# A change to a kernel

A Trainium2 kernel in Tile. Each change is traced through the code before it is run; then its result is given, and at the end why.

## The inputs

From the reference program:

~~~python
D_MODEL = 1024
BATCH = 1
SEQ = 512
DEPTH = 1
SB_HEADS = 8
SB_HEAD_DIM = 64
SB_WIDTH = SB_HEADS * SB_HEAD_DIM
MLA_HEADS = 8
MLA_NOPE_DIM = 64
MLA_ROPE_DIM = 32
MLA_V_DIM = 64
MLA_Q_RANK = 384
MLA_KV_RANK = 256
MLA_QK_DIM = MLA_NOPE_DIM + MLA_ROPE_DIM
MLA_WIDTH = MLA_HEADS * MLA_V_DIM
ROPE_THETA = 10000.0
Q_BLOCK = 128
N_GROUPS = 4
EXPERTS_PER_GROUP = 8
N_EXPERTS = N_GROUPS * EXPERTS_PER_GROUP
TOP_K_IN_GROUP = 2
D_EXPERT = 256
DEEPNORM_ALPHA = (2.0 * DEPTH) ** 0.25
DEEPNORM_BETA = (8.0 * DEPTH) ** -0.25
LN_EPS = 1e-5
RMS_EPS = 1e-6
IN_SPLITS = (SB_WIDTH, SB_WIDTH, SB_WIDTH, MLA_Q_RANK, MLA_KV_RANK, MLA_ROPE_DIM, D_MODEL, D_MODEL)
IN_COLS = sum(IN_SPLITS)
N_MOD = 6
kernel_name = "hybrid_sb_mla_hmoe_deepnorm_adaln"
~~~

The reference program's inputs, by name, type and shape:

~~~text
x: float32 [1, 512, 1024]
c: float32 [1, 1024]
positions: int32 [1, 512]
w_ada: float32 [1, 1024, 6144]
b_ada: float32 [1, 6144]
w_in: float32 [1, 1024, 4256]
mla_q_norm_g: float32 [1, 384]
w_q_up: float32 [1, 384, 768]
mla_kv_norm_g: float32 [1, 256]
w_kv_up: float32 [1, 256, 1024]
w_branch_sb: float32 [1, 512, 1024]
w_branch_mla: float32 [1, 512, 1024]
w_out: float32 [1, 1024, 1024]
ln1_g: float32 [1, 1024]
ln1_b: float32 [1, 1024]
w_router_group: float32 [1, 1024, 4]
b_router_group: float32 [1, 4]
w_router_expert: float32 [1, 1024, 32]
b_router_expert: float32 [1, 32]
w_exp_gate: float32 [1, 32, 1024, 256]
w_exp_up: float32 [1, 32, 1024, 256]
w_exp_down: float32 [1, 32, 256, 1024]
ln2_g: float32 [1, 1024]
ln2_b: float32 [1, 1024]
~~~

## The kernel

This version passes the check below. Parts that the changes do not touch are left out, as marked.

~~~python
import math
from collections import deque
from contextlib import ExitStack
import concourse.bass as bass
import concourse.tile as tile
from concourse import mybir
from concourse.bass import ds
from concourse.masks import make_identity
from concourse._compat import with_exitstack
F32 = mybir.dt.float32
F32R = mybir.dt.float32r
BF16 = mybir.dt.bfloat16
# ... lines 13 to 19 left out
P = 128
D = 1024
S = 512
NT = S // P
KD = D // P
H = 8
HP = H // 2
# ... lines 27 to 29 left out
NSLOT = 2 * S
# ... lines 31 to 45 left out
C_Q, C_K, C_V, C_QD, C_KVD, C_KR, C_G = 0, 512, 1024, 1536, 1920, 2176, 2208
@with_exitstack
def tile_layer(ctx: ExitStack, tc: tile.TileContext, x, c, positions, w_ada, b_ada, w_in, mla_q_norm_g, w_q_up,
               mla_kv_norm_g, w_kv_up, w_branch_sb, w_branch_mla, w_out, ln1_g, ln1_b, w_router_group,
# ... lines 50 to 52 left out
    PE, ACT, DVE, POOL, SP = nc.tensor, nc.scalar, nc.vector, nc.gpsimd, nc.sync
    def gran(tag, shape, dtype=F32, name=None):
        return mp.tile([P] + shape, dtype, name=name or tag, tag=tag, bufs=1)
# ... lines 56 to 62 left out
    def tmp(tag, shape, dtype=F32, name=None):
        return mp.tile([P] + shape, dtype, name=name or tag, tag=tag, bufs=2)
    x2 = x[0]
    wada = w_ada[0]
    win = w_in[0]
    cp = ctx.enter_context(tc.tile_pool(name="cp", bufs=1))
    mp = ctx.enter_context(tc.tile_pool(name="mp", bufs=1))
# ... lines 70 to 79 left out
    identb = cp.tile([P, P], BF16, name="identb")
    DVE.tensor_copy(identb, ident)
    msk_sb = cp.tile([P, P], BF16, name="msk_sb")
    POOL.memset(msk_sb, 0.0)
    POOL.affine_select(msk_sb, msk_sb, [[-1, P]], ALU.is_gt, NEG, base=0, channel_multiplier=1)
# ... lines 85 to 89 left out
    POOL.affine_select(triu, triu, [[1, P]], ALU.is_gt, 0.0, base=0, channel_multiplier=-1)
# ... lines 91 to 106 left out
    Ys = dr.tile([NY, D], F32, name="Ys")
    zero = [(u.row + P, (u.ntl - 1) * P) for u in (pairs + quads)[:-1]]
    zero += [(quads[-1].row, P * quads[-1].ntl)] + [(lo, P) for lo in range(YO, NY, P)]
    def zero_fill(n):
        for lo, m in zero[:n]:
            to = Ys[lo:lo + m, :].rearrange("r (h n) -> (r h) n", h=2).rearrange("(p a) n -> p a n", a=max(1, m // 64))
            SP.dma_start(to, zt[0:min(P, 2 * m)].unsqueeze(1).to_broadcast([min(P, 2 * m), max(1, m // 64), 512]))
        del zero[:n]
    crow = ring("sc")[0:8, 0:P]
    SP.dma_start(crow, c.rearrange("b (k p) -> (b k) p", p=P))
    vrow = ring("sc")[0:53, 0:P]
    ACT.dma_start(vrow[0:48], b_ada.rearrange("b (k p) -> (b k) p", p=P))
    ACT.dma_start(vrow[48:51], mla_q_norm_g.rearrange("b (k p) -> (b k) p", p=P))
# ... lines 120 to 131 stand in the diff
    ps_ = ps.__enter__()
    def pt(tag, bufs, name):
        return ps_.tile([P, 512], F32, tag=tag, bufs=bufs, name=name)
    xcs, adas, w1s = {}, {}, {}
    def load_x(j, n=1):
        t = tmp("al", [NT, P], F32, "xc") if n == 1 else gran({2: "W1", 4: "W0"}[n], [NT, n * P], F32, "xc")
        SP.dma_start(t, x2[:, j * P:(j + n) * P].rearrange("(t p) d -> p t d", p=P))
        for i in range(n):
            xcs[j + i] = t[:, :, i * P:(i + 1) * P]
    def load_ada(j):
        n = 1 if j < 2 else 2
        if n == 1:
            t = gran(f"G{j}", [2, KD, P], F32, "ada")
            adas[j] = [t[:, b] for b in range(2)]
        else:
            adas[j] = [gran(g, [KD, 2 * P], F32, "ada") for g in {2: ("R4", "R5"), 4: ("G2", "G3"), 6: ("Q0", "Q1")}[j]]
        for b in range(2):
            SP.dma_start(adas[j][b], wada[:, b * D + j * P:b * D + (j + n) * P].rearrange("(k p) n -> p k n", p=P))
    def load_w1(j):
        t = tmp("raw", [2, 384], F32, "w1")
        SP.dma_start(t, win[j * P:(j + 1) * P, 0:2 * 512].rearrange("p (b n) -> p b n", b=2)[:, :, 0:384])
# ... lines 153 to 163 left out
    pcm = pt("m", 1, "pcm")
    PE.transpose(pcm[:, 0:8], crow, ident[:8, :8])
    rtx = cp.tile([P, 1280], F32, name="rtx")
    rt2 = rtx[:, 512:1280]
    cact = rt2[:, 0:256].rearrange("p (k n) -> p k n", n=32)
    brow = rt2[:, 256:768]
    DVE.tensor_copy(cact, pcm[:, 0:8].unsqueeze(2).to_broadcast([P, KD, 32]))
    bcol = cp.tile([P, 53], F32, name="bcol")
    s1c = cp.tile([P, KD], F32, name="s1c")
    sh1c = cp.tile([P, KD], F32, name="sh1c")
    def mod_rows(j):
        n = adas[j][0].shape[2]
        pm = pt("m", 1, f"pm{j}")
# ... lines 177 to 186 left out
    def mod_cols(j):
        pc = pt("av", 1, f"pc{j}")
        for b in range(2):
            PE.matmul(pc[:, b:b + 1], mods[j][b], sel, start=True, stop=True)
        DVE.tensor_scalar(sh1c[:, j:j + 1], pc[:, 0:1], bcol[:, j:j + 1], None, ALU.add)
        DVE.tensor_scalar(s1c[:, j:j + 1], pc[:, 1:2], 1.0, bcol[:, KD + j:KD + j + 1], ALU.add, ALU.add)
    def x_tr(j):
        px = pt("m", 1, f"px{j}")
# ... lines 195 to 197 left out
    def make_u(j, px=None):
        px = px or x_tr(j)
        ACT.activation(part(uh, j), px, AF.Identity, bias=sh1c[:, j:j + 1], scale=s1c[:, j:j + 1])
        uf = tmp("be", [S], F32, "uf")
        DVE.tensor_scalar(uf, px, s1c[:, j:j + 1], sh1c[:, j:j + 1], ALU.mult, ALU.add)
        DVE.tensor_tensor(part(ul, j), uf, part(uh, j).bitcast(F32), ALU.subtract)
    def split_w1(j):
        hi = tmp("whi", [768], F32R, "w1h")
        lo = tmp("wlo", [768], F32R, "w1l")
        w = w1s[j].rearrange("p b n -> p (b n)")
        ACT.copy(hi, w)
        DVE.tensor_tensor(lo, w, hi.bitcast(F32), ALU.subtract)
        return hi, lo
    raws = {}
# ... lines 212 to 216 left out
    class Queue:
        def __init__(self):
            self.items, self.at, self.gen = [], 0, None
        def add(self, *a):
            self.items.append(Item(*a))
# ... lines 222 to 231 left out
        def pull(self, n):
            while n > 0:
                if self.gen is None:
                    if self.at >= len(self.items):
                        return
                    self.ahead(self.at)
                    self.gen = self.items[self.at].run(self.items[self.at].w)
                try:
                    next(self.gen)
                    n -= 1
                except StopIteration:
                    self.items[self.at].done = True
                    self.at += 1
                    self.gen = None
        def until(self, name):
            while any(not it.done and it.name == name for it in self.items):
                self.pull(1)
        def drain(self):
            while self.at < len(self.items):
                self.pull(1)
    fq = Queue()
    def raw_load(key, parts):
        def load():
            if key in raws:
                return
            t = tmp("raw", [KD, 256], F32)
            for lo, n, src in parts:
                SP.dma_start(t[:, :, lo:lo + n], src.rearrange("(k p) n -> p k n", p=P))
            raws[key] = t
        return load
    def split_cols(key, off):
        def split():
            w = raws[key][:, :, off:off + P]
            hi = tmp("whi", [KD, P], F32R, "whi")
            lo = tmp("wlo", [KD, P], F32R, "wlo")
            ACT.copy(hi, w)
            DVE.tensor_tensor(lo, w, hi.bitcast(F32), ALU.subtract)
            return hi, lo
        return split
    def mm_run(evac, nk, rh, rl):
        def run(w):
            a = pt("fil", 2, "acc")
            for k in range(nk):
                for n, (w_, u_) in enumerate(((w[0], rh), (w[0], rl), (w[1], rh))):
                    PE.matmul(a, w_[:, k, :], part(u_, k), start=(k == 0 and n == 0), stop=(k == nk - 1 and n == 2))
                yield
            evac(a)
        return run
    def win_item(name, key, off, parts, evac):
        fq.add(name, raw_load(key, parts), split_cols(key, off), mm_run(evac, KD, uh, ul))
    qk3 = [(0, P, win[:, 384:512]), (P, P, win[:, 896:1024])]
    win_item("q3", "qk3", 0, qk3, lambda a: evac_q(a, 3))
    win_item("k3", "qk3", P, qk3, lambda a: ACT.copy(kT[:, 3, :], a))
    def evac_v(i):
        def f(a):
            vt = tmp("al", [S], F32, "vt")
            ACT.copy(vt, a)
            pv = pt("t", 2, "pv")
            for t in range(NT):
                PE.transpose(pv[:, t * P:(t + 1) * P], vt[:, t * P:(t + 1) * P], ident)
            DVE.tensor_copy(vsb[:, :, i * P:(i + 1) * P], pv.rearrange("p (t n) -> p t n", t=NT))
        return f
    for i in range(4):
        win_item("v", f"v{i // 2}", (i % 2) * P, [(0, 256, win[:, C_V + (i // 2) * 256:C_V + (i // 2) * 256 + 256])], evac_v(i))
    px0 = pt("t", 2, "px0")
# ... lines 297 to 299 left out
    pvt = pt("av", 1, "pvt")
    PE.transpose(pvt[:, 0:53], vrow, ident[:53, :53])
    DVE.tensor_copy(bcol, pvt[:, 0:53])
    mod_cols(0)
    make_u(0, px0)
    acc = [pt(t, 2, f"acc{n}") for n, t in enumerate(["fil", "fil", "z", "z", "t", "t"])]
    hl = split_w1(0)
    mod_rows(1)
    for j in range(KD):
# ... lines 309 to 314 left out
        if j + 1 < KD:
            mod_cols(j + 1)
            make_u(j + 1)
            nhl = split_w1(j + 1)
        if j == KD - 1:
            fq.ahead(0, 1)
        for m in range(6):
            for n, (w_, u_) in enumerate(((hl[0], uh), (hl[0], ul), (hl[1], uh))):
                PE.matmul(acc[m], w_[:, m * P:(m + 1) * P], part(u_, j), start=(j == 0 and n == 0), stop=(j == KD - 1 and n == 2))
        if j + 1 < KD:
            hl = nhl
# ... lines 326 to 337 stand in the diff
    posi = gran("W0", [S], I32, "posi")
    SP.dma_start(posi, positions.partition_broadcast(P) if len(positions.shape) == 1 else positions[0].partition_broadcast(P))
    ang = gran("G0", [S], F32, "ang")
    nn = gran("G1", [S], F32, "nn")
    tm = gran("G2", [S], F32, "tm")
    POOL.tensor_copy(ang, posi)
    POOL.tensor_scalar(ang, ang, rc[:, 0:1], None, ALU.mult)
    POOL.tensor_scalar(nn, ang, 1.0 / TWO_PI, rc[:, 3:4], ALU.mult, ALU.add)
    POOL.tensor_scalar(nn, nn, MAGIC, None, ALU.add)
    POOL.tensor_scalar(nn, nn, MAGIC, None, ALU.subtract)
    POOL.tensor_scalar(tm, nn, C1, None, ALU.mult)
    POOL.tensor_tensor(ang, ang, tm, ALU.subtract)
    POOL.tensor_scalar(tm, nn, C2, None, ALU.mult)
# ... lines 351 to 357 stand in the diff
    def load_ra(half, k):
        def f():
            t = tmp("raw", [4, 512], F32, "ra")
            SP.dma_start(t, wada[k * P:(k + 1) * P, 2 * D + half * 2048:2 * D + (half + 1) * 2048].rearrange("p (g n) -> p g n", g=4))
            ra[half, k] = t
        return f
    macc = {}
# ... lines 365 to 371 stand in the diff
            for g in range(0, 4, 2):
                o, v = macc[half][:, g:g + 2, :], ra[half, k][:, g:g + 2, :]
                if k == 0:
                    DVE.tensor_scalar(o, v, cact[:, k, 0:1], None, ALU.mult)
                else:
                    DVE.scalar_tensor_tensor(o, v, cact[:, k, 0:1], o, ALU.mult, ALU.add)
            if k == KD - 1:
                prow = pt("m", 1, f"prow{half}")
                for g in range(4):
                    PE.matmul(prow[32 * g:32 * g + 32, :], onesf[:, 0:32], macc[half][:, g, :], start=True, stop=True)
                r = tmp("al", [512], F32, "rrow")
                DVE.tensor_tensor(r, prow, brow, ALU.add)
                for g in range(4):
# ... lines 385 to 403 stand in the diff
                sumq[i // 3] = pt("m", 1, f"sum{i}")
                PE.matmul(sumq[i // 3], onesf, sqt, start=True, stop=True)
                rms_scale(i // 3)
        return f
    epsr = cp.tile([P, 2], F32, name="epsr")
    POOL.memset(epsr[:, 0:1], RMS_EPS)
    POOL.memset(epsr[:, 1:2], LN_EPS)
    def rms_scale(which):
        r = tmp("be", [S], F32, "rs")
# ... lines 413 to 423 stand in the diff
        ACT.copy(hi, ext)
        DVE.tensor_tensor(lo_, ext, hi.bitcast(F32), ALU.subtract)
        return hi, lo_
    def evac_kr(a):
        krt = tmp("be", [S], F32, "krt")
# ... lines 429 to 439 stand in the diff
        fq.until("v")
# ... lines 441 to 451 stand in the diff
        if i == 0:
            wTs[h] = gran(f"W{h % 2}", [NT, S], F32, "wT")
        px = pt("t", 2, "px")
        for kt in range(i + 1):
# ... lines 456 to 461 stand in the diff
        def flush():
            h, i, w = pend.popleft()
            trans(h, i, w)
            if h % 2 and i == NT - 1:
                attn_out(h // 2, v, oh, ol)
        credit = 0.0
        for h, i in steps:
            if before is not None and i == 0:
                before(h)
            pend.append((h, i, score(h, i)))
            credit += npull
            k = int(credit)
            credit -= k
            fq.pull(k)
            while len(pend) > lag:
# ... lines 477 to 487 stand in the diff
        ACT.activation(be[:, 0:W], z[:, 0:W], AF.Sigmoid, scale=0.125)
        sc = ring("sc")
        POOL.memset(sc[:, W - 1:W], 1.0)
        DVE.tensor_tensor_scan(sc[:, 0:W - 1][:, ::-1], al[:, 1:W][:, ::-1], al[:, 1:W][:, ::-1], 1.0, ALU.mult, ALU.bypass)
        w = ring("w")
        POOL.tensor_tensor(w[:, 0:W], be[:, 0:W], sc[:, 0:W], ALU.mult)
# ... lines 494 to 539 stand in the diff
            if hp not in rq:
                t = tmp("raw", [3, 2, P], F32, "rq")
                for k in range(3):
                    SP.dma_start(t[:, k, :, 0:96],
                                 w_q_up[0][k * P:(k + 1) * P, hp * 192:(hp + 1) * 192].rearrange("p (h n) -> p h n", h=2))
                rq[hp] = t
        return f
    def split_q(h):
        def f():
            t = rq[h // 2]
            if h % 2 == 0:
                POOL.tensor_copy(t[:, :, :, 96:112], t[:, :, :, 80:96])
                POOL.tensor_copy(t[:, :, :, 112:128], t[:, :, :, 64:80])
            hi = tmp("whi", [3, P], F32R, "whi")
            lo = tmp("wlo", [3, P], F32R, "wlo")
            ACT.copy(hi, t[:, :, h % 2, :])
            DVE.tensor_tensor(lo, t[:, :, h % 2, :], hi.bitcast(F32), ALU.subtract)
            return hi, lo
# ... lines 558 to 564 stand in the diff
            DVE.tensor_tensor(tq[64:96], a[96:128], rtab[96:128], ALU.mult)
            POOL.tensor_tensor(q_[64:96], q_[64:96], tq[64:96], ALU.add)
        return f
    for h in range(H):
        fq.add(f"qu{h}", load_rq(h // 2), split_q(h), mm_run(evac_qu(h), 3, dqh, dql))
    def branch(wb, oh, ol, evac, name):
        rb = {}
        def load(cc):
            def f():
                if cc not in rb:
                    t = tmp("raw", [4, 256], F32, "rb")
                    SP.dma_start(t, wb[0][:, cc * 256:(cc + 1) * 256].rearrange("(k p) n -> p k n", p=P))
                    rb[cc] = t
            return f
        def split(m):
            def f():
                w = rb[m // 2][:, :, (m % 2) * P:(m % 2) * P + P]
                hi = tmp("whi", [4, P], F32R, "whi")
                lo = tmp("wlo", [4, P], F32R, "wlo")
                ACT.copy(hi, w)
                DVE.tensor_tensor(lo, w, hi.bitcast(F32), ALU.subtract)
                return hi, lo
            return f
# ... lines 588 to 599 stand in the diff
        DVE.tensor_scalar(st[:, 1:2], st[:, 0:1], -MLA_SCALE, None, ALU.mult)
        w = ring("w")
        ACT.activation(w[:, 0:W], z[:, 0:W], AF.Exp, scale=MLA_SCALE, bias=st[:, 1:2], accum_out=st[:, 2:3])
# ... lines 603 to 615 stand in the diff
        for n in range(2):
            lo = slice(n * 2 * P, (n + 1) * 2 * P)
            DVE.tensor_tensor(mixl[n][:, m, :], g0[:, lo], part(mixh, m)[:, lo].bitcast(F32), ALU.subtract)
    branch(w_branch_mla, omh, oml, evac_mix, "ymla")
    xr = [gran(t, [2, D], F32, f"xr_{t}") for t in ("B0", "B1")]
    gate = gran("Q0", [2, D], F32, "gate")
    gate1, gate2 = gate[:, 0, :], gate[:, 1, :]
    mvec = modd.rearrange("(v r) n -> v (r n)", r=2)
    for n in range(2):
        SP.dma_start(xr[n], x2[n * 256:(n + 1) * 256, :].rearrange("(t p) d -> p t d", p=P))
# ... lines 626 to 628 left out
    for n, v in enumerate((ln1_g[0], ln1_b[0], mvec[1], mvec[2])):
# ... lines 630 to 634 left out
    wr = rt2[:, 0:320].rearrange("p (k n) -> p k n", n=40)
    wg = rt2[:, 320:640].rearrange("p (k n) -> p k n", n=40)
    br, cs0, cs1 = rt2[:, 640:680], rt2[:, 680:720], rt2[:, 720:760]
# ... lines 638 to 641 left out
    for n, v in enumerate((ln1_g[0], ln1_b[0], mvec[1], mvec[2])):
# ... lines 643 to 649 left out
    def router_consts():
        pv = pt("m", 1, "pvr")
# ... lines 652 to 658 left out
        DVE.tensor_tensor(wg, wr, vr[:, 0, :].unsqueeze(2).to_broadcast([P, KD, 40]), ALU.mult)
        pc = pt("m", 1, "pcr")
        for k in range(KD):
            PE.matmul(pc[:, 0:40], onesf, wg[:, k, :], start=(k == 0), stop=(k == KD - 1))
        for k in range(KD):
            PE.matmul(pc[:, 64:104], vr[:, 1, k:k + 1].to_broadcast([P, P]), wr[:, k, :], start=(k == 0), stop=(k == KD - 1))
        DVE.tensor_copy(cs0, pc[:, 0:40])
        DVE.tensor_tensor(cs1, pc[:, 64:104], br, ALU.add)
    xhd = dr.tile([S, D], F32, name="xhd")
    xnd = dr.tile([S // 2, D], F32, name="xnd")
    wo = {}
    wtag = {(0, 0): ("W0", "W1"), (0, 1): ("RB",), (1, 0): ("Q1", "G2"), (1, 1): ("RB",)}
    def load_wo(nh, kh):
        def f():
            t = tmp("raw", [4, 512], F32, "rwo")
            SP.dma_start(t, w_out[0][kh * 512:(kh + 1) * 512, nh * 512:(nh + 1) * 512].rearrange("(k p) n -> p k n", p=P))
            raws["wo", nh, kh] = t
        return f
    def split_wo(nh, kh):
        t = raws["wo", nh, kh]
        tags = wtag[nh, kh]
        if len(tags) == 1:
            w8 = gran(tags[0], [KD, 512], F32R, "wo")
            hi, lo = w8[:, 0:4, :], w8[:, 4:8, :]
        else:
            hi, lo = (gran(g, [4, 512], F32R, "wo") for g in tags)
        for k in range(4):
            if nh:
                DVE.tensor_tensor(t[:, k, :], t[:, k, :], gate1[:, 512:1024], ALU.mult)
            ACT.copy(hi[:, k, :], t[:, k, :])
            DVE.tensor_tensor(lo[:, k, :], t[:, k, :], hi[:, k, :].bitcast(F32), ALU.subtract)
        wo[nh, kh] = (hi, lo)
# ... lines 691 to 699 left out
    def mm_o(a, t, k, nh, first, last):
        hi, lo = wo[nh, k // 4]
        mh, ml = mixh[:, k, t * P:(t + 1) * P], mixl[t // 2][:, k, (t % 2) * P:(t % 2 + 1) * P]
        for n, (u_, w_) in enumerate(((mh, hi), (ml, hi), (mh, lo))):
            PE.matmul(a, u_, w_[:, k % 4, :], start=first and n == 0, stop=last and n == 2)
    u2 = {}
    ew = {}
    etags = ["B2", "B3", "G3", "G0", "G1", "W0", "raw", "raw", "R4", "R5", "W1", "B0", "Q1", "G2", "B1"]
# ... lines 708 to 710 left out
    for u in units:
        u.g0 = len(grans)
# ... lines 713 to 716 left out
    def gran_tile(i):
        sl = i % NG
        if sl not in egran:
            egran[sl] = (tmp if etags[sl] == "raw" else gran)(etags[sl], [2 * D], F32, f"ex{sl}")
        return egran[sl]
    gval = {}
    def load_gran(i, eng=None):
# ... lines 724 to 729 left out
        if eng is not None:
            if ("n", e) not in gval:
                gval["n", e] = SP.value_load(cni[0:1, e:e + 1], min_val=0, max_val=S)
            kw = dict(cond=gval["n", e] > 0)
        if e < NF:
            wsel = lambda w_, k: w_[0, e].rearrange("(p k) f -> p k f", k=k)
        else:
# ... lines 737 to 739 left out
            wsel = lambda w_, k: w_[0][ds(er, 1)].rearrange("a (p k) f -> (a p) k f", k=k)
        if q < 2:
            t = egran[sl].rearrange("p (s k f) -> p s k f", s=2, k=4)
            for s_, w_ in enumerate((w_exp_gate, w_exp_up)):
                SP.dma_start(t[:, s_], wsel(w_, KD)[:, 4 * q:4 * q + 4, :], **kw)
# ... lines 745 to 748 left out
    for nh, kh in ((0, 0), (0, 1), (1, 0), (1, 1)):
        fq.add("wo", load_wo(nh, kh), lambda: 0, lambda w: iter(()))
    fq.until("ymla")
    for nh, kh in ((0, 0), (0, 1)):
        load_wo(nh, kh)() if ("wo", nh, kh) not in raws else None
        split_wo(nh, kh)
    a4 = [pt(t, 2, f"o{n}") for n, t in enumerate(("z", "z", "t", "t"))]
# ... lines 756 to 758 left out
    for k in range(KD):
        if k == 4:
            split_wo(1, 0)
            lng1 = gran("W1", [2, D], F32, "lng1")
# ... lines 763 to 765 left out
            for n, v in enumerate((ln1_g, ln1_b)):
# ... lines 767 to 776 left out
    rtab_s = identb.bitcast(F32)[0:32, 32:64]
    for lo, us in ((0, pairs), (16, quads[0:3]), (28, quads[3:4])):
# ... lines 779 to 781 left out
    POOL.iota(iot, [[1, P]], base=0, channel_multiplier=0, allow_small_or_imprecise_dtypes=True)
    pcol = cp.tile([P, 1], F32, name="pcol")
    POOL.iota(pcol, [[0, 1]], base=0, channel_multiplier=1, allow_small_or_imprecise_dtypes=True)
    kc = cp.tile([P, 36], F32, name="kc")
    for o, v in ((kc[:, 0:32], iot[:, 0:32]), (kc[:, 32:33], pcol)):
        POOL.tensor_scalar(o, v, -32768.0, float(NF) * 32768.0, ALU.mult, ALU.add)
        POOL.tensor_scalar(o, o, 0.0, None, ALU.max)
        POOL.tensor_tensor(o, o, v, ALU.subtract)
# ... lines 790 to 801 left out
    prk = pt("av", 1, "prk")
# ... lines 803 to 811 left out
    def norm1_out(t):
        r = xr[t // 2][:, t % 2, :]
        m = mv[:, t, :]
        v = tmp("wlo", [D], F32, "xh")
# ... lines 816 to 825 left out
    def affine_t(dst, src, tag, name):
        for hh in range(2):
            px = pt(tag, 2, name)
# ... lines 829 to 837 left out
    def route_half(t, hh):
        r = xr[t // 2][:, t % 2, :]
        if hh == 0:
            vTs[t] = tmp("whi", [KD, P], F32, "vT")
            pls[t] = pt("t", 2, "pl")
        px = pt("z", 2, "pu")
# ... lines 844 to 847 left out
        ACT.copy(vTs[t][:, 4 * hh + 2:4 * hh + 4, :], pv[:, 2:4])
        for k in range(4 * hh, 4 * hh + 4):
            PE.matmul(pls[t][:, 0:40], vTs[t][:, k, :], wg[:, k, :], start=(k == 0), stop=(k == KD - 1))
    def route(t):
# ... lines 852 to 858 left out
        DVE.tensor_tensor(el, el, ixf[:, t, 0:4].unsqueeze(2).to_broadcast([P, 4, 8]), ALU.add)
# ... lines 860 to 868 left out
    ah = {t: pt("fil", 2, "oh") for t in range(2)}
# ... lines 870 to 872 left out
    for t in range(NT):
        a = ah[t] if t < 2 else pt("fil", 2, "oh")
# ... lines 875 to 906 left out
    with tc.manual_schedule(engines={mybir.EngineType.DVE}):
# ... lines 908 to 910 left out
        DVE.tensor_tensor(cnt[:, 1, :], cnt[:, 1, :], cnt[:, 0, :], ALU.subtract)
        DVE.tensor_scalar(cnt[:, 1, 2:32], cnt[:, 1, 2:32], cnt[:, 0, 1:2], None, ALU.subtract)
        rk = cp.tile([P, NT, 32], F32, name="rk")
        DVE.tensor_tensor(rk, prk[:, 0:128].rearrange("p (t e) -> p t e", t=NT), cnt[:, 1, :].unsqueeze(1).to_broadcast([P, NT, 32]), ALU.add)
# ... lines 915 to 917 left out
        DVE.tensor_tensor(pm_, A, rk.unsqueeze(2).to_broadcast([P, NT, 2, 32]), ALU.mult)
        DVE.reduce_sum(posf, pm_, axis=AX.X)
# ... lines 920 to 923 left out
        DVE.tensor_scalar(hlf[:, 0, :], hlf[:, 0, :], MAGIC, None, ALU.subtract)
        DVE.scalar_tensor_tensor(hlf[:, 1, :], hlf[:, 0, :], -float(P), pf8, ALU.mult, ALU.add)
        lo1 = tmp("al", [8, P], BF16, "lo1")
        DVE.tensor_tensor(lo1, iot.unsqueeze(1).to_broadcast([P, 8, P]), hlf[:, 1, :].unsqueeze(2).to_broadcast([P, 8, P]), ALU.is_equal)
        hi1 = cp.tile([P, 8, 3, 8], BF16, name="hi1")
        DVE.tensor_tensor(hi1[:, :, 0, :], iot[:, 0:8].unsqueeze(1).to_broadcast([P, 8, 8]), hlf[:, 0, :].unsqueeze(2).to_broadcast([P, 8, 8]), ALU.is_equal)
        DVE.tensor_scalar(hi1[:, :, 1, :], hi1[:, :, 0, :], pcol, None, ALU.mult)
        DVE.tensor_tensor(hi1[:, :, 2, :], hi1[:, :, 0, :], tcon.unsqueeze(2).to_broadcast([P, 8, 8]), ALU.mult)
# ... lines 932 to 936 left out
        gidx_at = DVE.tensor_tensor(gidx, gif[:, 0, :], gif[:, 1, :], ALU.add).ins
# ... lines 938 to 940 left out
    row0 = identb.bitcast(F32)[:, 0:32]
# ... lines 942 to 944 left out
    row = lambda ap, n: ap.unsqueeze(1).to_broadcast([32, n, 32])
    col = lambda ap, n: ap.unsqueeze(2).to_broadcast([32, n, 32])
    i32 = ident[0:32, 0:32]
    cols = kc[0:32]
    with tc.issue_after(gidx_at), tc.manual_schedule(engines={mybir.EngineType.DVE}):
# ... lines 950 to 960 left out
        DVE.tensor_tensor(k32[:, 8], i32, cols[:, 1:2].to_broadcast([32, 32]), ALU.mult)
# ... lines 962 to 967 left out
        for t in range(NTL):
            for lo, hi, r in ((0, 16, 64), (16, 32, 32)):
                DVE.tensor_scalar(sti[:, t, lo:hi], by_slot[:, 2, lo:hi], float(r * t), float(NSLOT), ALU.add, ALU.min)
        DVE.tensor_copy(row0, prk[:, 352:384])
    def y_rows():
        y2 = tmp("al", [4, NT, 32], F32, "y2")
        bc = lambda ap: ap.unsqueeze(1).to_broadcast([P, NT, 32])
# ... lines 975 to 977 left out
        DVE.tensor_tensor(yo[:, 1, :], yo[:, 1, :], yo[:, 0, :], ALU.subtract)
# ... lines 979 to 982 left out
        DVE.tensor_tensor(rk3, rk, bc(cnt[:, 1, :]), ALU.subtract)
        DVE.tensor_scalar(rk3[:, :, 1], rk[:, :, 1], -1.0, float(NSLOT - 1), ALU.mult, ALU.add)
        DVE.tensor_tensor(sel_, rk3, bc(yo[:, 2, :]), ALU.is_ge)
        DVE.tensor_tensor(pm_[:, 0], rk3, bc(yo[:, 2, :]), ALU.subtract)
# ... lines 987 to 989 left out
        DVE.tensor_tensor(yo[:, 3, :], row0, yo[:, 1, :], ALU.subtract)
# ... lines 991 to 999 left out
    XAB = [gran(t, [4, NPAD], F32, f"X{t}") for t in ("RA", "RB")]
# ... lines 1001 to 1003 left out
    def gather(*ns):
        for n in ns:
            xgs[n] = tmp("wlo" if n > 3 else "whi", [D], F32, "xg")
            POOL.indirect_dma_start(out=xgs[n], out_offset=None, in_=xhd[:, :],
                                    in_offset=bass.IndirectOffsetOnAxis(ap=gidx[:, n:n + 1], axis=0),
                                    bounds_check=S - 1, oob_is_err=False)
# ... lines 1010 to 1014 left out
    def combine_weights():
        DVE.tensor_tensor(eg, Lg[:, :, 0:4], gm[:, :, 0:1].to_broadcast([P, NT, 4]), ALU.subtract)
        ACT.activation(eg, eg, AF.Exp)
        DVE.reduce_sum(wt[:, :, 0], eg, axis=AX.X)
        DVE.tensor_tensor(wt[:, :, 1], em[:, :, 1], em[:, :, 0], ALU.subtract)
# ... lines 1020 to 1031 left out
    with tc.issue_after(gidx_at):
# ... lines 1033 to 1035 left out
    def overflow_list():
        over = ovt
        for k in range(TOV):
# ... lines 1039 to 1042 left out
            DVE.tensor_scalar(over[:, 3, :, k], cnt[:, 0, :], lim, None, ALU.subtract)
            DVE.tensor_scalar(over[:, 4, :, k], yo[:, 1, :], lim, None, ALU.add)
        has = over[:, 0].rearrange("p e k -> p (e k)")
        at = over[:, 1].rearrange("p e k -> p (e k)")
# ... lines 1047 to 1049 left out
    def overflow_item(j):
# ... lines 1051 to 1054 left out
        for q, v in enumerate((iot[:, 0:32].unsqueeze(2).to_broadcast([P, 32, TOV]), over[:, 2], over[:, 3], over[:, 4])):
# ... lines 1056 to 1060 left out
    def xcopy(n, t):
# ... lines 1062 to 1064 left out
        if n == 0:
            xt = (rings["w"][0], rtx[:, 0:1024], rings["sc"][0])[t]
            xt = (xt.rearrange("p a n -> p (a n)") if t != 1 else xt).rearrange("p (k r) -> p k r", k=KD)
            for b in range(2):
                lo = NSLOT - (t + 1) * u.r if b else t * u.r
                for hh in range(2):
                    o, i = xt[:, 4 * hh:4 * hh + 4, u.r * b:u.r * (b + 1)], XAB[hh][:, :, lo:lo + u.r]
                    (ACT.copy if hh else DVE.tensor_copy)(o, i[:, :, ::-1] if b else i)
            xT[u, t] = xt
            return
        xt = tmp("wlo" if t else "whi", [KD, P], F32, f"xT{t}")
        eng = ACT if t else DVE
        for b, e in enumerate(u.es):
            o = eng.value_load(sti[0:1, t, e:e + 1], min_val=0, max_val=NSLOT)
            for hh in range(2):
                (ACT.copy if eng is ACT else eng.tensor_copy)(xt[:, 4 * hh:4 * hh + 4, u.r * b:u.r * (b + 1)], XAB[hh][:, :, ds(o, u.r)])
        xT[u, t] = xt
    def gate_up(u, t, ps_t, ks=range(KD)):
        for k in ks:
            for b, e in enumerate(u.es):
                rows = slice(u.r * b, u.r * (b + 1))
                PE.matmul(ps_t[rows, :], xT[u, t][:, k, rows], ew[e, k // 4][:, :, k % 4, :], start=(k == 0), stop=(k == KD - 1))
# ... lines 1087 to 1106 left out
    def down(u, t, pys, nhs=(0, 1)):
        for nh in nhs:
            for k in range(2):
                for b, e in enumerate(u.es):
                    rows = slice(u.r * b, u.r * (b + 1))
                    PE.matmul(pys[nh][rows, :], hT[u, min(t, 1)][:, t // 2, k, rows],
                              ew[e, 2][:, k, nh * 512:(nh + 1) * 512], start=(k == 0), stop=(k == 1))
    yb = [rings["w"][0].rearrange("p a n -> p (a n)"), rings["sc"][0].rearrange("p a n -> p (a n)"), rtx[:, 0:1024]]
    def y_evac(u, t, pys):
        if t < u.ntl:
            y = yb[t]
            for nh in range(2):
                cols_ = slice(nh * 512, (nh + 1) * 512)
# ... lines 1120 to 1124 left out
    def y_store(u):
        if u.ntl > 1:
            n = SP.value_load(fl[0:1, u.fl:u.fl + 1], min_val=0, max_val=S)
            for t in range(1, u.ntl):
                SP.dma_start(y_rows_of(u, t), yb[t], cond=(n > u.r * t), cond_hint=False)
    def tiles(u, f, run, t=1):
# ... lines 1131 to 1135 left out
    lng2 = [rtx[:, 0:D], None]
    lrow, pick = [], cp.tile([36, 4], F32R, name="pick")
    def norm_rows():
        raw = tmp("wlo", [D], F32, "lraw")
        DVE.memset(raw[0:36], 0.0)
        for lo in (0, 32):
            for i, v in enumerate((ln2_g, ln2_b, ln1_g, ln1_b)):
                POOL.dma_start(raw[lo + i:lo + i + 1], v)
        lrow.append(raw)
    def split_rows():
        raw = lrow[0]
        lrow[0] = tmp("wlo", [D], F32R, "lrow")
        DVE.tensor_copy(lrow[0][0:36], raw[0:36])
        DVE.tensor_tensor(lrow[0][32:36], raw[32:36], lrow[0][32:36].bitcast(F32), ALU.subtract)
# ... lines 1150 to 1161 left out
    def select_tr():
        for a in range(units[-1].ntl):
            pse = pt("z", 2, "pse")
            for t in range(NT):
                PE.transpose(pse[:, t * P:(t + 1) * P], selw[:, a, t], ident)
            ACT.copy(sel_y[:, a].rearrange("p t n -> p (t n)"), pse)
    sel_y = egran[1][:, D:2 * D].rearrange("p (a t n) -> p a t n", a=2, t=NT)
    dg = egran[1][:, 0:D].rearrange("p (t j n) -> p t j n", t=NT, j=2)
    def broadcast(v, dst, scale):
        for h in range(2):
            pb = pt("z", 2, "pb")
            PE.matmul(pb, pick[:, v:v + 1].to_broadcast([36, P]), lrow[0][0:36, h * 512:(h + 1) * 512], start=True, stop=True)
# ... lines 1174 to 1447 left out
def kernel(**inputs):
# ... lines 1449 to 1453 left out
    for name in _INS + ["rope_const"]:
        a = rope_constants() if name == "rope_const" else _np.ascontiguousarray(inputs[name])
        arrays[f"in_{name}_dram"] = a
        args.append(nc.dram_tensor(f"in_{name}_dram", a.shape, mybir.dt.from_np(a.dtype), kind="ExternalInput").ap())
    for i, (shape, dtype) in enumerate(_OUTS):
        dt = mybir.dt.from_np(_np.dtype(dtype))
        args.append(nc.dram_tensor(f"out_{i}_dram", shape, dt, kind="ExternalOutput").ap())
# ... lines 1461 to 1465 left out
~~~

## The check

Each version is built for the chip and then run in the instruction-level simulator with its race detector on. The run must end, and the outputs must be finite and agree with the reference within bounds. A version can fail by a data race, a semaphore race, a deadlock, NaN or inf, wrong values, a read of memory that it has not written, or a refusal by the build. The simulator fills memory that was never written with NaN and refuses most reads of bytes that still belong to an earlier tile. Tile gives a tile its slot at its first write; tiles of one tag take their slots in the order in which the code first writes them, while other ready work may be reordered; a deadlock over slots is found when the kernel is built.

## Change 1, to the kernel above

~~~diff
--- before.py
+++ after.py
@@ -120,12 +120,9 @@
     ACT.dma_start(vrow[51:53], mla_kv_norm_g.rearrange("b (k p) -> (b k) p", p=P))
     uh = gran("RA", [KD, S], F32R, "uh")
     ul = gran("RB", [KD, S], F32R, "ul")
-    qz = [gran(f"B{n}", [4, S], F32, f"qz{n}") for n in range(2)]
+    qT = gran("B0", [HP, S], F32, "qT")
     kT = gran("B2", [HP, S], F32, "kT")
     vsb = gran("B3", [NT, 512], F32, "vsb")
-    for h in range(H):
-        lo = 64 * (1 - h % 2)
-        POOL.memset(qz[h // 4][lo:lo + 64, h % 4, :], 0.0)
     def part(tiles, k):
         return tiles[k // 4][:, k % 4, :] if isinstance(tiles, list) else tiles[:, k, :]
     ps = tc.tile_pool(name="ps", bufs=1, space=PSUM)
@@ -326,12 +323,11 @@
         if j in (0, 2, 4):
             mod_rows(j + 2)
     def evac_q(a, p):
-        ACT.copy(qz[p // 2][0:64, 2 * (p % 2), :], a[0:64])
-        DVE.tensor_copy(qz[p // 2][64:128, 2 * (p % 2) + 1, :], a[64:128])
+        (ACT.copy if p % 2 else DVE.tensor_copy)(qT[:, p, :], a)
     for p in range(3):
         evac_q(acc[p], p)
     for p in range(3):
-        (ACT.copy if p % 2 else DVE.tensor_copy)(kT[:, p, :], acc[3 + p])
+        (DVE.tensor_copy if p % 2 else ACT.copy)(kT[:, p, :], acc[3 + p])
     rc = cp.tile([P, 4], F32, name="rc")
     SP.dma_start(rc, rope_const)
     rtab = rtx[:, 0:512]
@@ -351,7 +347,11 @@
     POOL.tensor_tensor(ang, ang, tm, ALU.subtract)
     POOL.tensor_scalar(ang, ang, rc[:, 1:2], math.pi, ALU.add, ALU.min)
     POOL.tensor_scalar(ang, ang, -math.pi, None, ALU.max)
-    gat = [gran(f"G{n}", [4, S], F32, f"gat{n}") for n in range(4)]
+    gat = {}
+    def gate_part(i):
+        if i // 4 not in gat:
+            gat[i // 4] = gran(f"G{i // 4}", [4, S], F32, f"gat{i // 4}")
+        return gat[i // 4][:, i % 4, :]
     modd = dr.tile([8, 512], F32, name="modd")
     POOL.memset(brow, 0.0)
     ra = {}
@@ -365,7 +365,7 @@
     def run_ra(half, k):
         def f(w):
             if k == 0:
-                macc[half] = gran(f"Q{half}", [4, 512], F32, "macc")
+                macc[half] = gran("G3", [4, 512], F32, "macc")
                 for g in range(4):
                     lo = 2 * D + half * 2048 + g * 512
                     SP.dma_start(brow[32 * g:32 * g + 1, :], b_ada[:, lo:lo + 512])
@@ -385,19 +385,26 @@
                     SP.dma_start(modd[half * 4 + g:half * 4 + g + 1, :], r[32 * g:32 * g + 1, :])
             yield
         return f
-    for i in range(16):
-        win_item("g", f"g{i // 2}", (i % 2) * P, [(0, 256, win[:, C_G + (i // 2) * 256:C_G + (i // 2) * 256 + 256])],
-                 lambda a, i=i: ACT.activation(part(gat, i), a, AF.Sigmoid))
-        fq.add("mod", load_ra(i // KD, i % KD), lambda: 0, run_ra(i // KD, i % KD))
+    mods_ = deque((half, k) for half in range(2) for k in range(KD))
+    def mod_item():
+        if mods_:
+            half, k = mods_.popleft()
+            fq.add("mod", load_ra(half, k), lambda: 0, run_ra(half, k))
     sumq = {}
-    qdf = [gran("Q0", [4, S], F32, "qdf0"), gran("Q1", [3, S], F32, "qdf1")]
-    sqt = qdf[1][:, 2, :]
+    raw_d = gran("G2", [4, S], F32, "qdf")
+    sqt = raw_d[:, 3, :]
+    dqt, dlt, dkt = (gran(t, [4, S], F32R, n) for t, n in (("Q0", "dqh"), ("B1", "dql"), ("Q1", "dk")))
+    dqh, dql, dkh, dkl = dqt[:, 0:3, :], dlt[:, 0:3, :], dkt[:, 0:2, :], dkt[:, 2:4, :]
+    d_raw = lambda i: raw_d[:, i % 3, :]
+    d_hi = lambda i: dqh[:, i, :] if i < 3 else dkh[:, i - 3, :]
+    d_lo = lambda i: dql[:, i, :] if i < 3 else dkl[:, i - 3, :]
+    krope = rt2[64:96, 0:512]
     def evac_d(i):
         def f(a):
-            ACT.copy(part(qdf, i), a)
+            ACT.copy(d_raw(i), a)
             first, last = i in (0, 3), i in (2, 4)
             sq = sqt if first else tmp("al", [S], F32, "sq")
-            DVE.tensor_tensor(sq, a, part(qdf, i), ALU.mult)
+            DVE.tensor_tensor(sq, a, d_raw(i), ALU.mult)
             if not first:
                 POOL.tensor_tensor(sqt, sqt, sq, ALU.add)
             if last:
@@ -413,11 +420,13 @@
         ACT.activation(r, sumq[which], AF.Sqrt, scale=1.0 / (KVR if which else QR), bias=epsr[:, 0:1])
         DVE.reciprocal(r, r)
         for i in ((3, 4) if which else (0, 1, 2)):
-            DVE.scalar_tensor_tensor(part(qdf, i), part(qdf, i), bcol[:, 48 + i:49 + i], r, ALU.mult, ALU.mult)
+            DVE.scalar_tensor_tensor(d_raw(i), d_raw(i), bcol[:, 48 + i:49 + i], r, ALU.mult, ALU.mult)
+            ACT.copy(d_hi(i), d_raw(i))
+            DVE.tensor_tensor(d_lo(i), d_raw(i), d_hi(i).bitcast(F32), ALU.subtract)
     def split_kr():
-        raw = raws["d2"]
+        raw = raws["kr"]
         ext = tmp("raw", [KD, P], F32, "ext")
-        for lo, a, n in ((0, 128, 32), (32, 128, 32), (64, 128, 32), (96, 144, 16), (112, 128, 16)):
+        for lo, a, n in ((0, 0, 32), (32, 0, 32), (64, 0, 32), (96, 16, 16), (112, 0, 16)):
             POOL.tensor_copy(ext[:, :, lo:lo + n], raw[:, :, a:a + n])
         hi = tmp("whi", [KD, P], F32R, "whi")
         lo_ = tmp("wlo", [KD, P], F32R, "wlo")
@@ -429,11 +438,17 @@
         DVE.tensor_tensor(krt[64:96], a[64:96], rtab[64:96], ALU.mult)
         tq = tmp("al", [S], F32, "tq")
         DVE.tensor_tensor(tq[64:96], a[96:128], rtab[96:128], ALU.mult)
-        POOL.tensor_tensor(qdf[1][64:96, 1, :], krt[64:96], tq[64:96], ALU.add)
-    for i in range(5):
-        parts = [(0, 256, win[:, C_QD + (i // 2) * 256:C_QD + (i // 2) * 256 + 256])] if i < 4 else [(0, 160, win[:, C_QD + 512:C_G])]
-        win_item("d", f"d{i // 2}", (i % 2) * P, parts, evac_d(i))
-    fq.add("kr", lambda: None, split_kr, mm_run(evac_kr, KD, uh, ul))
+        POOL.tensor_tensor(krope, krt[64:96], tq[64:96], ALU.add)
+    for i, key, off, lo, n in ((3, "d3", 0, C_KVD, 256), (4, "d3", P, C_KVD, 256), (0, "d0", 0, C_QD, 256), (1, "d0", P, C_QD, 256), (2, "d2", 0, C_QD + 256, P)):
+        win_item("d", key, off, [(0, n, win[:, lo:lo + n])], evac_d(i))
+        mod_item()
+    for i in range(16):
+        win_item("g", f"g{i // 2}", (i % 2) * P, [(0, 256, win[:, C_G + (i // 2) * 256:C_G + (i // 2) * 256 + 256])],
+                 lambda a, i=i: ACT.activation(gate_part(i), a, AF.Sigmoid))
+        mod_item()
+        if i == 11:
+            fq.add("kr", raw_load("kr", [(0, 32, win[:, C_KR:C_G])]), split_kr, mm_run(evac_kr, KD, uh, ul))
+    assert not mods_
     with tc.manual_schedule(engines={mybir.EngineType.Activation}):
         fq.until("k3")
         ACT.activation(rtab, ang, AF.Sin, scale=rc[:, 2:3])
@@ -441,11 +456,14 @@
     wTs = {}
     def attn_out(hp, v, oh, ol):
         po = pt("av", 1, "po")
+        def part_out(kt, b):
+            h = 2 * hp + b
+            return PE.matmul(po[64 * b:64 * b + 64, kt * P:512], v[:, kt, h * 64:(h + 1) * 64], wTs[h][:, kt, kt * P:512],
+                             start=(kt == 0), stop=(kt == NT - 1))
         for kt in range(NT):
-            for b in range(2):
-                h = 2 * hp + b
-                PE.matmul(po[64 * b:64 * b + 64, kt * P:512], v[:, kt, h * 64:(h + 1) * 64], wTs[h][:, kt, kt * P:512],
-                          start=(kt == 0), stop=(kt == NT - 1))
+            i1 = part_out(kt, 1).ins
+            with tc.issue_after(i1):
+                part_out(kt, 0)
         ACT.copy(oh[:, hp, :], po)
         DVE.tensor_tensor(ol[:, hp, :], po, oh[:, hp, :].bitcast(F32), ALU.subtract)
     def trans(h, i, w):
@@ -456,6 +474,30 @@
             PE.transpose(px[:, kt * P:(kt + 1) * P], w[:, kt * P:(kt + 1) * P], ident)
         f = ACT.copy if (i % 2 == 0) else DVE.tensor_copy
         f(wTs[h][:, 0:i + 1, i * P:(i + 1) * P], px[:, 0:(i + 1) * P].rearrange("p (k n) -> p k n", n=P))
+    def attention_sb(v, oh, ol, npull):
+        pend, credit = [], 0.0
+        def flush():
+            for h, i, w in pend:
+                trans(h, i, w)
+            if pend and i == NT - 1:
+                attn_out(h // 2, v, oh, ol)
+            pend.clear()
+        for hp in range(HP):
+            for i in range(NT):
+                W = (i + 1) * P
+                zs = [pt("z", 2, "z") for b in range(2)]
+                for b in range(2):
+                    rows = slice(64 * b, 64 * b + 64)
+                    PE.matmul(zs[b][:, 0:W], qT[rows, hp, i * P:(i + 1) * P], kT[rows, hp, 0:W], start=True, stop=False)
+                for z in zs:
+                    PE.matmul(z[:, i * P:W], identb, msk_sb, start=False, stop=True)
+                flush()
+                pend += [(2 * hp + b, i, weights_sb(zs[b], W)) for b in range(2)]
+                credit += npull
+                n = int(credit)
+                credit -= n
+                fq.pull(n)
+        flush()
     def attention(score, v, oh, ol, npull, lag, before=None):
         steps = [(h, i) for h in range(H) for i in range(NT)]
         pend = deque()
@@ -477,11 +519,7 @@
                 flush()
         while pend:
             flush()
-    def score_sb(h, i):
-        W = (i + 1) * P
-        z = pt("z", 2, "z")
-        PE.matmul(z[:, 0:W], qz[h // 4][:, h % 4, i * P:(i + 1) * P], kT[:, h // 2, 0:W], start=True, stop=False)
-        PE.matmul(z[:, i * P:W], identb, msk_sb, start=False, stop=True)
+    def weights_sb(z, W):
         be = tmp("be", [512], F32, "be")
         al = tmp("al", [512], F32, "al")
         ACT.activation(al[:, 0:W], z[:, 0:W], AF.Sigmoid, scale=-0.125)
@@ -494,46 +532,63 @@
         return w
     osh = gran("R4", [HP, S], F32R, "osh")
     osl = gran("R5", [HP, S], F32R, "osl")
-    attention(score_sb, vsb, osh, osl, (22 * 8 + 16) / 32.0, 1)
-    fq.drain()
-    dq = gran("RA", [7, S], F32R, "dq")
-    dqh, dql, zt = dq[:, 0:3], dq[:, 3:6], dq[:, 6].bitcast(F32)
+    vm_ = []
+    def load_kv():
+        t = tmp("raw", [2, D], F32, "rkv")
+        SP.dma_start(t, w_kv_up[0].rearrange("(k p) n -> p k n", p=P))
+        raws["kv"] = t
+    def split_kv(b):
+        def f():
+            rk4 = raws["kv"].rearrange("p k (h n) -> p k h n", h=H)
+            hi = tmp("whi", [2, H, 64], F32R, "whi")
+            lo = tmp("wlo", [2, H, 64], F32R, "wlo")
+            for k in range(2):
+                ACT.copy(hi[:, k], rk4[:, k, :, 64 * b:64 * b + 64])
+                DVE.tensor_tensor(lo[:, k], rk4[:, k, :, 64 * b:64 * b + 64], hi[:, k].bitcast(F32), ALU.subtract)
+            return hi, lo
+        return f
+    def km_part(h):
+        return (km_["B2"][:, h, :] if h < 4 else ra_()[:, h - 4, :])
+    km_, ra8 = {}, []
+    def ra_():
+        if not ra8:
+            ra8.append(gran("RA", [KD, S], F32, "kq"))
+        return ra8[0]
+    def qm_part(h):
+        if "B0" not in km_:
+            km_["B0"] = gran("B0", [4, S], F32, "qm0")
+        return km_["B0"][:, h, :] if h < 4 else ra_()[:, h, :]
+    def run_k(w):
+        km_["B2"] = gran("B2", [4, S], F32, "km0")
+        for hp in range(HP):
+            if hp in (0, 2):
+                o = km_["B2"] if hp == 0 else ra_()[:, 0:4, :]
+                POOL.tensor_copy(o[64:96], krope.unsqueeze(1).to_broadcast([32, 4, S]))
+            a = pt("fil", 2, "akn")
+            for k in range(2):
+                for n, (w_, u_) in enumerate(((w[0], dkh), (w[0], dkl), (w[1], dkh))):
+                    PE.matmul(a, w_[:, k, 2 * hp:2 * hp + 2, :], part(u_, k), start=(k == 0 and n == 0), stop=(k == 1 and n == 2))
+                yield
+            ACT.copy(km_part(2 * hp)[0:64], a[0:64])
+            DVE.tensor_copy(km_part(2 * hp + 1)[0:64], a[64:128])
+    def run_v(w):
+        vm_.append(gran("B3", [NT, 512], F32, "vm"))
+        for t in range(NT):
+            a = pt("fil", 2, "av")
+            for k in range(2):
+                for n, (w_, u_) in enumerate(((w[0], dkh), (w[0], dkl), (w[1], dkh))):
+                    PE.matmul(a, part(u_, k)[:, t * P:(t + 1) * P], w_[:, k, :, :], start=(k == 0 and n == 0), stop=(k == 1 and n == 2))
+                yield
+            (ACT.copy if t % 2 else DVE.tensor_copy)(vm_[0][:, t, :], a)
+    attention_sb(vsb, osh, osl, 11.5)
+    fq.add("kv", load_kv, split_kv(0), run_k)
+    fq.add("kv", lambda: None, split_kv(1), run_v)
+    fq.until("kv")
+    vm = vm_[0]
+    zt = dqt[:, 3, :].bitcast(F32)
     POOL.memset(zt, 0.0)
-    dkvo = gran("RB", [KD, S], F32R, "dkvo")
-    dkh, dkl, omh = dkvo[:, 0:2, :], dkvo[:, 2:4, :], dkvo[:, 4:8, :]
-    for i in range(5):
-        hi, lo = (dqh[:, i, :], dql[:, i, :]) if i < 3 else (dkh[:, i - 3, :], dkl[:, i - 3, :])
-        ACT.copy(hi, part(qdf, i))
-        DVE.tensor_tensor(lo, part(qdf, i), hi.bitcast(F32), ALU.subtract)
-    qm = [gran(f"B{n}", [4, S], F32, f"qm{n}") for n in range(2)]
-    km = [gran(t, [4, S], F32, f"km_{t}") for t in ("B2", "Q0")]
-    vm = gran("B3", [NT, 512], F32, "vm")
-    for n in range(2):
-        POOL.tensor_copy(km[n][64:96], qdf[1][64:96, 1, :].unsqueeze(1).to_broadcast([32, 4, S]))
-    rkv = tmp("raw", [2, D], F32, "rkv")
-    SP.dma_start(rkv, w_kv_up[0].rearrange("(k p) n -> p k n", p=P))
-    rk4 = rkv.rearrange("p k (h n) -> p k h n", h=H)
-    nhl = []
-    for b in range(2):
-        hi = tmp("whi", [2, H, 64], F32R, "whi")
-        lo = tmp("wlo", [2, H, 64], F32R, "wlo")
-        for k in range(2):
-            ACT.copy(hi[:, k], rk4[:, k, :, 64 * b:64 * b + 64])
-            DVE.tensor_tensor(lo[:, k], rk4[:, k, :, 64 * b:64 * b + 64], hi[:, k].bitcast(F32), ALU.subtract)
-        nhl.append((hi, lo))
-    for hp in range(HP):
-        a = pt("fil", 2, "akn")
-        for k in range(2):
-            for n, (w_, u_) in enumerate(((nhl[0][0], dkh), (nhl[0][0], dkl), (nhl[0][1], dkh))):
-                PE.matmul(a, w_[:, k, 2 * hp:2 * hp + 2, :], u_[:, k, :], start=(k == 0 and n == 0), stop=(k == 1 and n == 2))
-        ACT.copy(part(km, 2 * hp)[0:64], a[0:64])
-        DVE.tensor_copy(part(km, 2 * hp + 1)[0:64], a[64:128])
-    for t in range(NT):
-        a = pt("fil", 2, "av")
-        for k in range(2):
-            for n, (w_, u_) in enumerate(((nhl[1][0], dkh), (nhl[1][0], dkl), (nhl[1][1], dkh))):
-                PE.matmul(a, u_[:, k, t * P:(t + 1) * P], w_[:, k, :, :], start=(k == 0 and n == 0), stop=(k == 1 and n == 2))
-        (ACT.copy if t % 2 else DVE.tensor_copy)(vm[:, t, :], a)
+    oo = gran("RB", [KD, S], F32R, "oo")
+    oml, omh = oo[:, 0:4, :], oo[:, 4:8, :]
     rq = {}
     def load_rq(hp):
         def f():
@@ -558,7 +613,7 @@
         return f
     def evac_qu(h):
         def f(a):
-            q_ = part(qm, h)
+            q_ = qm_part(h)
             ACT.copy(q_[0:64], a[0:64])
             tq = tmp("al", [S], F32, "tq")
             DVE.tensor_tensor(q_[64:96], a[64:96], rtab[64:96], ALU.mult)
@@ -588,12 +643,12 @@
         for m in range(KD):
             fq.add(name, load(m // 2), split(m), mm_run(lambda a, m=m: evac(a, m), 4, oh, ol))
     zero_fill(6)
-    branch(w_branch_sb, osh, osl, lambda a, m: DVE.tensor_tensor(part(gat, m), a, part(gat, m), ALU.mult), "ysb")
+    branch(w_branch_sb, osh, osl, lambda a, m: DVE.tensor_tensor(gate_part(m), a, gate_part(m), ALU.mult), "ysb")
     fq.until("qu0")
     def score_mla(h, i):
         W = (i + 1) * P
         z = pt("z", 2, "z")
-        PE.matmul(z[:, 0:W], part(qm, h)[0:96, i * P:(i + 1) * P], part(km, h)[0:96, 0:W], start=True, stop=False)
+        PE.matmul(z[:, 0:W], qm_part(h)[0:96, i * P:(i + 1) * P], km_part(h)[0:96, 0:W], start=True, stop=False)
         PE.matmul(z[:, i * P:W], identb, msk_mla, start=False, stop=True)
         st = mp.tile([P, 4], F32, name="st", tag="st", bufs=4)
         DVE.reduce_max(st[:, 0:1], z[:, 0:W], axis=AX.X)
@@ -603,13 +658,12 @@
         DVE.reciprocal(st[:, 3:4], st[:, 2:3])
         DVE.tensor_scalar(w[:, 0:W], w[:, 0:W], st[:, 3:4], None, ALU.mult)
         return w
-    oml = gran("Q1", [HP, S], F32R, "oml")
     attention(score_mla, vm, omh, oml, 54 / 32.0, 1, before=lambda h: (fq.until(f"qu{h}"), zero_fill(4)))
     fq.drain()
     mixh = gran("RA", [KD, S], F32R, "mixh")
     mixl = [gran(t, [KD, 2 * P], F32R, f"mixl_{t}") for t in ("R4", "R5")]
     def evac_mix(a, m):
-        g0, g1 = part(gat, m), part(gat, 8 + m)
+        g0, g1 = gate_part(m), gate_part(8 + m)
         DVE.tensor_tensor(g1, a, g1, ALU.mult)
         DVE.tensor_tensor(g0, g0, g1, ALU.add)
         ACT.copy(part(mixh, m), g0)
~~~

### Trace

1. Hunks in order.
- 120: qz0/qz1 and their memsets go; `qT` takes tag B0, B1 is free.
- 326: `evac_q` copies a whole pair; the engines for kT are swapped.
- 351: `gat` is made lazily through `gate_part`.
- 365: macc moves from Q0/Q1 to G3.
- 385: queue order becomes d, g0 to g11, kr, g12 to g15; `raw_d` on G2, dqh/dql/dk on Q0/B1/Q1, `krope` inside rtx.
- 413, 429: rms_scale splits hi/lo; kr has its own load.
- 441, 456: attn_out is ordered b=1 then b=0; `attention_sb` scores two heads per step.
- 477, 494: `weights_sb`; kv work becomes queue items; km and qm on B2, B0, RA; zt in Q0; oo on RB.
- 558 to end: `qm_part`, `km_part`, `gate_part`; oml moves from Q1 to RB.

2. qT. `qT[:, p, :]` gets [128, 512] for p = 0, 1, 2 from acc, and p = 3 through item "q3". The read `qT[rows, hp, i*P:(i+1)*P]` with rows 0:64 or 64:128 takes K = 64, and kT has the same rows. The old zero rows made K = 128 give the same sum, so the memsets are not missed. qT slot 3 must be written before hp = 3: `fq.until("k3")` drains q3 and k3 first. Closed.

3. Row tiles and PSUM. At step hp = 0, i = 0: W = 128; b = 0 writes zs[0] from rows 0:64, b = 1 writes zs[1] from rows 64:128. Can different row tiles meet in one bank? The two z tiles are separate 2 KiB tiles of a two-buffer tag, hence separate banks. The mask matmul into zs[0] uses all 128 rows, so it shares row groups with the first write; the Trainium skill's TensorE page states that MATMULs start and complete in program order. Its danger is for concurrent disjoint row tiles in one bank, and here none are disjoint. `start=True` opens each bank alone. Closed.

4. flush scoping. `for h, i, w in pend` makes h and i local in `flush`. On the first call pend is empty, and `if pend and i == NT - 1` stops at pend. At hp = 1, i = 0, pend holds (0,3) and (1,3): trans both, then attn_out(0). At hp = 1, i = 1, trans(2,0) makes a new W0 after attn_out(0) has been traced. The last flush after the loop gives attn_out(3). At most two w pieces await transposition when flush runs before `weights_sb`; the old lag of 1 also reached two at `while len(pend) > lag`. The ring body is left out.

5. attn_out. po[64:128] and po[0:64] are different quadrants, so both `start=(kt == 0)` clears keep apart. `.ins` is taken from the matmul; the file takes `.ins` from a DVE call as `gidx_at`. The edge runs from the later traced instruction to the earlier one, so it makes no cycle.

6. The mods count. `mod_item` runs once after each of 5 d items (half 0, k = 0..4), then after g0 (k = 5), g1, g2 (k = 7), g3 (half 1, k = 0) to g10 (k = 7). 5 + 11 = 16, so the assert holds. macc[0] is last read at g2's mod, macc[1] first written at g3's. gat[3] on G3 is first written by gate 12, after both. First-write order on G3 is ada, macc0, macc1, gat3. Closed.

7. krope over live constants. `rt2[64:96, 0:512]` covers cact (0:256) and half of brow (256:512). Does any mod read them afterwards? kr is added after g11's mod_item, when mods_ is already empty, and the queue runs in order. All are views of rtx, so Tile orders the overwrite after the DVE reads. krope is read in run_k; the writes to wr and br in rt2 are traced after MLA attention. Closed.

8. raw_d on G2. The order is 3, 4, 0, 1, 2. Item 3 writes slot 0 and sqt (slot 3); item 4 writes slot 1, adds, sums; rms_scale(1) scales slots 0, 1 and writes dkh/dkl. Then 0 overwrites slot 0, and first = True rewrites sqt. Item 2 closes with rms_scale(0). gat[2] first appears at gate 8, later. tm, the earlier G2 tile, is used before. Closed.

9. Columns. d3/d4: 1920..2176. d0/d1: 1536..1792. d2: 1792..1920, off 0, 128 wide. kr: 2176..2208, offsets 0 and 16 inside the 32 loaded columns. bcol 48..50 and 51, 52 match. No unwritten column of the 256-wide raw tile is read.

10. kv items. run_k makes B2 after kT's last score. hp = 0 broadcasts krope to heads 0–3; hp = 2 creates RA and writes heads 4–7. uh in RA is last read by g15, earlier in the queue. Heads 0..7 go to B2[0..3] and RA[0..3]; qm heads 4..7 to RA[4..7]: no overlap. Rows 0:64 come from the evacuation, 64:96 from krope or evac_qu, and scores read 0:96. vm takes B3 after vsb's last attn_out. Both kv items are done before `vm = vm_[0]`. oo on RB follows ul's last use.

11. zt is `dqt[:, 3, :].bitcast(F32)`, memset before `zero_fill(6)`. dqt fills slots 0..2 only, so they are disjoint; gate on Q0 is first written later, and Tile holds it for the DMAs. Its shape is [128, 512], as `to_broadcast` needs. Closed.

12. Raw slots around kr. Tag raw has two buffers. Split_kr holds raws["kr"] and writes `ext`, also raw. Formerly kr stood last with no load behind it; now g12 loads "g6" next. Suspicion: if look-ahead loads g6 before split_kr runs, then kr and g6 hold both slots. ext waits for one, kr's reader is ext's own writer, and g12's split waits for kr's whi turn: a slot cycle. If each item is loaded and split before the next is loaded, ext takes g5's slot, which g11's split has released. The body of `ahead` is in lines 222 to 231, left out; printed lines do not decide which. This stays open.

13. Other slots. Q0: ada, dqt, gate. Q1: ada, dkt, wo. B1: dlt, xr. Each later first write is traced after the earlier tile's last read. The tags carry unchanged sizes (8 KiB for [4, 512] fp32), so space does not grow. rms_scale uses "m" for sumq and reads it at once; prow shares "m" in order.

14. PE legality: `part(dkh, k)` gives F32R slices written by ACT.copy or a DVE subtract with F32R output. POOL touches only SBUF (krope, tq, km). Legal.

15. Weighing: every printed access closes; the riskiest new access is krope over cact and brow, closed by kr being added after `mods_` is empty. The one open place is ext behind a possibly preloaded g6, which would end as a slot deadlock at build. As the printed lines do not show that look-ahead, the forecast is a pass with that reservation.

Verdict before the run: it passes the check (chance of passing: 62 in 100).

### Result

The version deadlocked.

~~~text
DeadlockException: Deadlock detected!
Tile ex3_3399 (needed by I-3400, InstDMACopy from kernel.py::798) is waiting for a slot of tag 'G0' of pool 'mp' (bufs=1); all of that tag's slots are held by gat0_1201.
Tile xr_B1_3071 (needed by I-3074, InstDMACopy from kernel.py::679) is waiting for a slot of tag 'B1' of pool 'mp' (bufs=1); all of that tag's slots are held by dql_583.
Tile gate_3072 (needed by I-3075, InstDMACopy from kernel.py::680) is waiting for a slot of tag 'Q0' of pool 'mp' (bufs=1); all of that tag's slots are held by dqh_582.
Tile ex4_3402 (needed by I-3403, InstDMACopy from kernel.py::801) is waiting for a slot of tag 'G1' of pool 'mp' (bufs=1); all of that tag's slots are held by gat1_1444.
Tile ext_1850 (needed by I-1851, InstTensorCopy from kernel.py::430) is waiting for a slot of tag 'raw' of pool 'mp' (bufs=2); all of that tag's slots are held by raw_1829, raw_1848.
Tile z_2029 (needed by I-2031, InstMatmult from kernel.py::491) is waiting for a slot of tag 'z' (without tag= or offset=, a tile's tag is its name) of pool 'ps' (bufs=2); all of that tag's slots are held by z_1961, z_1962.
If the tiles on a line above must be live at the same time, raise bufs= for their tag or give some of them another tag.
  line 1515, in kernel: with tile.TileContext(nc) as tc:
~~~

## Trying a fix

Step 12 of the trace found this fault. The message's `ext_1850` is the tile of `split_kr`; `raw_1829` and `raw_1848` are likely the kr and g6 loads, filling both `raw` slots. Loading kr already replicated removes the third tile.

~~~diff
--- before.py
+++ after.py
@@ -424,14 +424,4 @@
             ACT.copy(d_hi(i), d_raw(i))
             DVE.tensor_tensor(d_lo(i), d_raw(i), d_hi(i).bitcast(F32), ALU.subtract)
-    def split_kr():
-        raw = raws["kr"]
-        ext = tmp("raw", [KD, P], F32, "ext")
-        for lo, a, n in ((0, 0, 32), (32, 0, 32), (64, 0, 32), (96, 16, 16), (112, 0, 16)):
-            POOL.tensor_copy(ext[:, :, lo:lo + n], raw[:, :, a:a + n])
-        hi = tmp("whi", [KD, P], F32R, "whi")
-        lo_ = tmp("wlo", [KD, P], F32R, "wlo")
-        ACT.copy(hi, ext)
-        DVE.tensor_tensor(lo_, ext, hi.bitcast(F32), ALU.subtract)
-        return hi, lo_
     def evac_kr(a):
         krt = tmp("be", [S], F32, "krt")
@@ -448,5 +438,6 @@
         mod_item()
         if i == 11:
-            fq.add("kr", raw_load("kr", [(0, 32, win[:, C_KR:C_G])]), split_kr, mm_run(evac_kr, KD, uh, ul))
+            kr_parts = [(lo, n, win[:, C_KR + a:C_KR + a + n]) for lo, a, n in ((0, 0, 32), (32, 0, 32), (64, 0, 32), (96, 16, 16), (112, 0, 16))]
+            win_item("kr", "kr", 0, kr_parts, evac_kr)
     assert not mods_
     with tc.manual_schedule(engines={mybir.EngineType.Activation}):
~~~

The kr item now takes one `raw` tile, and `split_cols` releases it without needing another, so a preloaded g6 cannot block it. The five loads cover columns 0 to 127, exactly what the split reads, with the same values as `ext`. The new loads have runs of 16 or 32 elements, which are legal. The main risk is a fault in the later kv or MLA part that this deadlock hid; their printed slot orders close. Chance of passing: 83 in 100.

The patched version passed the check.

The run confirms that with `split_kr` and its `ext` gone the build ends and the check passes; the patched version was not run on a chip. It does not show which loads the two holders were, nor what `ahead` does. The patch cures the fault for the check and keeps the change's queue order. It gives up one load of 32 columns and the Pool copies for five loads of 128 columns in all.

## Why change 1 failed

The rule comes from the check's text: a tile gets its slot at its first write. That a slot is freed only after every access to its tile is how Tile releases tiles. An instruction that reads one tile of a tag and first writes another therefore needs two slots at once, and all of a two-slot tag. Before the change no load stood behind the kr item to claim the second slot.

On a chip. The build stops while the instructions are being ordered, so no program exists and nothing reaches a chip.

On a chip. The build stops while the instructions are being ordered, so no program exists and nothing reaches a chip.

The trace in hindsight. Step 12 found the place and the cycle, then left it open, and step 15 forecast a pass. What was assumed is that the next load might not come before the split. Printed code points against that, though the body of `ahead` is left out: `self.ahead(self.at)` is called before each item is run, `fq.ahead(0, 1)` is called inside the loop over `j`, and each item carries its load and its split as separate callables. The old kr item, added last and with an empty load, was also a sign that `ext` needed a free slot. The change put four gate items with two loads behind it, since i == 11 leaves g12 to g15, which use g6 and g7.

Step 6's count, 5 + 11 = 16, holds. Step 12's remark about g5's slot is also sound: g10 and g11 are the only items that use g5, so g11's split is its last reader. The weak point is step 15's forecast of a pass over a cycle that step 12 had described and not excluded. The patched version needs no answer about the look-ahead, because its kr item holds a single tile of the tag.

To carry over. When a queue item that takes an extra tile of a two-slot tag while still reading another tile of that tag is moved between items that load into the tag ahead of time, count the slots held at its first write.
